# Residual-stage PE changes: row broadcast by transpose, fp32 clock-keeping matmuls on the first weights, and a later place for the last weight split

A Trainium2 kernel in raw Bass, reviewed for correctness before it was run.

## The reference

~~~python
import math
import jax, jax.numpy as jnp
from jax import lax
import numpy as np
D_MODEL = 1024
BATCH = 1
SEQ = 1024
DEPTH = 2
SSM_HEADS = 16
SSM_HEAD_DIM = 64
SSM_INNER = SSM_HEADS * SSM_HEAD_DIM
SSM_GROUPS = 2
SSM_STATE = 128
SSM_CONV = 5
SSM_CHUNK = 128
SSM_XBC = SSM_INNER + 2 * SSM_GROUPS * SSM_STATE
POOL_WIDTH = D_MODEL
POOL_WINDOWS = (2, 4, 8, 16)
POOL_GROUP = POOL_WIDTH // len(POOL_WINDOWS)
EVEN_IN = SSM_INNER + SSM_XBC + 2 * SSM_HEADS + POOL_WIDTH
EVEN_MIX = SSM_INNER + POOL_WIDTH
ATT_HEADS = 8
ATT_HEAD_DIM = 64
ATT_BLOCK = 128
REL_BUCKETS = 32
REL_MAX_DIST = 128
FF = 2816
FF_CONV = 3
EPS = 1e-6
N_EVEN = (DEPTH + 1) // 2
N_ODD = DEPTH // 2
kernel_name = 'hybrid_ssd_pool_diffattn_encoder'
def rmsnorm(x, g):
    xf = x.astype(jnp.float32)
    y = xf * lax.rsqrt(jnp.mean(xf * xf, axis=-1, keepdims=True) + EPS)
    return (y * g.astype(jnp.float32)).astype(x.dtype)
def dwconv(x, w, b):
    width = w.shape[0]
    y = lax.conv_general_dilated(
        x, w[:, None, :].astype(x.dtype), window_strides=(1,),
        padding=[(width // 2, width // 2)],
        dimension_numbers=('NWC', 'WIO', 'NWC'),
        feature_group_count=x.shape[-1])
    return y + b.astype(x.dtype)
def segsum_exp(a):
    cs = jnp.cumsum(a, axis=-1)
    diff = cs[..., :, None] - cs[..., None, :]
    t = a.shape[-1]
    mask = jnp.tril(jnp.ones((t, t), dtype=bool))
    return jnp.exp(jnp.where(mask, diff, -jnp.inf))
def ssd_scan(x, dt, A, Bm, Cm):
    b, l, h, p = x.shape
    g, n = Bm.shape[-2:]
    r = h // g
    L = SSM_CHUNK
    c = l // L
    xd = (x * dt[..., None]).reshape(b, c, L, g, r, p)
    Bc = Bm.reshape(b, c, L, g, n)
    Cc = Cm.reshape(b, c, L, g, n)
    a = (dt * A).reshape(b, c, L, g, r).transpose(0, 3, 4, 1, 2)
    a_cs = jnp.cumsum(a, axis=-1)
    Lmat = segsum_exp(a)
    y_diag = jnp.einsum('bclgn,bcsgn,bgrcls,bcsgrp->bclgrp', Cc, Bc, Lmat, xd)
    decay_states = jnp.exp(a_cs[..., -1:] - a_cs)
    states = jnp.einsum('bclgn,bgrcl,bclgrp->bcgrpn', Bc, decay_states, xd)
    states = jnp.concatenate([jnp.zeros_like(states[:, :1]), states], axis=1)
    decay_chunk = segsum_exp(jnp.pad(a_cs[..., -1], ((0, 0), (0, 0), (0, 0), (1, 0))))
    states = jnp.einsum('bgrzc,bcgrpn->bzgrpn', decay_chunk, states)[:, :-1]
    y_off = jnp.einsum('bclgn,bcgrpn,bgrcl->bclgrp', Cc, states, jnp.exp(a_cs))
    return (y_diag + y_off).reshape(b, l, h, p)
def multiscale_pool(u):
    bsz, s, _ = u.shape
    cs = jnp.pad(jnp.cumsum(u.astype(jnp.float32), axis=1), ((0, 0), (1, 0), (0, 0)))
    pos = jnp.arange(s)
    outs = []
    for gi, w in enumerate(POOL_WINDOWS):
        lo = jnp.clip(pos - w // 2, 0, s)
        hi = jnp.clip(pos - w // 2 + w, 0, s)
        seg = cs[:, :, gi * POOL_GROUP:(gi + 1) * POOL_GROUP]
        cnt = (hi - lo).astype(jnp.float32)
        outs.append((seg[:, hi] - seg[:, lo]) / cnt[None, :, None])
    mean = jnp.concatenate(outs, axis=-1)
    return (mean - u.astype(jnp.float32)).astype(u.dtype)
def even_mixer(h, w_in, conv_w, conv_b, dt_bias, a_log, d_skip, ssm_norm, pool_w, pool_scale, w_out):
    bsz, s, _ = h.shape
    proj = h @ w_in
    z, xbc, dt_raw, u = jnp.split(
        proj, [SSM_INNER, SSM_INNER + SSM_XBC, SSM_INNER + SSM_XBC + 2 * SSM_HEADS], axis=-1)
    xbc = jax.nn.silu(dwconv(xbc, conv_w, conv_b))
    xs, Bm, Cm = jnp.split(xbc, [SSM_INNER, SSM_INNER + SSM_GROUPS * SSM_STATE], axis=-1)
    xs = xs.astype(jnp.float32).reshape(bsz, s, SSM_HEADS, SSM_HEAD_DIM)
    Bm = Bm.astype(jnp.float32).reshape(bsz, s, SSM_GROUPS, SSM_STATE)
    Cm = Cm.astype(jnp.float32).reshape(bsz, s, SSM_GROUPS, SSM_STATE)
    dt = jax.nn.softplus(dt_raw.astype(jnp.float32) + dt_bias.astype(jnp.float32).reshape(-1))
    dt_f, dt_b = dt[..., :SSM_HEADS], dt[..., SSM_HEADS:]
    A = -jnp.exp(a_log.astype(jnp.float32))
    flip = lambda t: jnp.flip(t, axis=1)
    y_f = ssd_scan(xs, dt_f, A[0], Bm, Cm)
    y_b = flip(ssd_scan(flip(xs), flip(dt_b), A[1], flip(Bm), flip(Cm)))
    y = y_f + y_b + xs * d_skip.astype(jnp.float32)[:, None]
    y = y.reshape(bsz, s, SSM_INNER)
    y = rmsnorm(y * jax.nn.silu(z.astype(jnp.float32)), ssm_norm).astype(h.dtype)
    pg = multiscale_pool(u).reshape(bsz, s, len(POOL_WINDOWS), POOL_GROUP)
    yp = jnp.einsum('bsgc,gcd->bsgd', pg, pool_w).reshape(bsz, s, POOL_WIDTH) * pool_scale
    return jnp.concatenate([y, yp.astype(h.dtype)], axis=-1) @ w_out
def t5_bucket(rel):
    half = REL_BUCKETS // 2
    max_exact = half // 2
    ret = (rel > 0).astype(jnp.int32) * half
    n = jnp.abs(rel)
    nf = jnp.maximum(n, 1).astype(jnp.float32)
    large = max_exact + (jnp.log(nf / max_exact) / math.log(REL_MAX_DIST / max_exact)
                         * (half - max_exact)).astype(jnp.int32)
    large = jnp.minimum(large, half - 1)
    return ret + jnp.where(n < max_exact, n, large)
def odd_mixer(h, w_qkv, lam_q1, lam_k1, lam_q2, lam_k2, subln, w_o, rel_table, layer_idx):
    bsz, s, _ = h.shape
    H, dh = ATT_HEADS, ATT_HEAD_DIM
    q, k, v = jnp.split(h @ w_qkv, 3, axis=-1)
    q = q.reshape(bsz, s, H, 2, dh)
    k = k.reshape(bsz, s, H, 2, dh)
    v = v.reshape(bsz, s, H, 2 * dh)
    lam_init = 0.8 - 0.6 * math.exp(-0.3 * layer_idx)
    f32 = jnp.float32
    lam = (jnp.exp(jnp.sum(lam_q1.astype(f32) * lam_k1.astype(f32)))
           - jnp.exp(jnp.sum(lam_q2.astype(f32) * lam_k2.astype(f32))) + lam_init)
    nblk = s // ATT_BLOCK
    qb = jnp.moveaxis(q.reshape(bsz, nblk, ATT_BLOCK, H, 2, dh), 1, 0)
    kpos = jnp.arange(s)
    scale = dh ** -0.5
    def block(args):
        qi, i = args
        qpos = i * ATT_BLOCK + jnp.arange(ATT_BLOCK)
        bias = rel_table[t5_bucket(kpos[None, :] - qpos[:, None])]
        bias = bias.transpose(2, 0, 1).astype(f32)
        sc = jnp.einsum('bqhmd,bkhmd->bhmqk', qi, k).astype(f32) * scale + bias[None, :, None]
        p = jax.nn.softmax(sc, axis=-1)
        a = p[:, :, 0] - lam * p[:, :, 1]
        return jnp.einsum('bhqk,bkhe->bqhe', a.astype(v.dtype), v)
    o = lax.map(block, (qb, jnp.arange(nblk)))
    o = jnp.moveaxis(o, 0, 1).reshape(bsz, s, H, 2 * dh)
    o = rmsnorm(o, subln) * (1.0 - lam_init)
    return o.reshape(bsz, s, H * 2 * dh) @ w_o
def conv_glu(h, w_up, conv_w, conv_b, w_down):
    gate, val = jnp.split(h @ w_up, 2, axis=-1)
    gate = dwconv(gate, conv_w, conv_b)
    return (jax.nn.silu(gate) * val) @ w_down
def setup_inputs(seed: int = 0) -> dict:
    key = jax.random.key(seed)
    ks = iter(jax.random.split(key, 40))
    nrm = lambda shape, sc: jax.random.normal(next(ks), shape, jnp.float32) * sc
    D = D_MODEL
    x = nrm((BATCH, SEQ, D), 1.0)
    c = nrm((BATCH, D), 1.0)
    norm_g = 1.0 + nrm((DEPTH, 4, D), 0.05)
    w_ada = nrm((DEPTH, D, 6 * D), 0.5 * D ** -0.5)
    b_ada = nrm((DEPTH, 6 * D), 0.02)
    e_w_in = nrm((N_EVEN, D, EVEN_IN), D ** -0.5)
    e_conv_w = nrm((N_EVEN, SSM_CONV, SSM_XBC), SSM_CONV ** -0.5)
    e_conv_b = nrm((N_EVEN, SSM_XBC), 0.02)
    dt0 = jnp.exp(jax.random.uniform(next(ks), (N_EVEN, 2, SSM_HEADS), jnp.float32,
                                     math.log(1e-3), math.log(1e-1)))
    e_dt_bias = dt0 + jnp.log(-jnp.expm1(-dt0))
    e_a_log = jnp.log(jax.random.uniform(next(ks), (N_EVEN, 2, SSM_HEADS), jnp.float32, 1.0, 16.0))
    e_d_skip = 1.0 + nrm((N_EVEN, SSM_HEADS), 0.1)
    e_ssm_norm = 1.0 + nrm((N_EVEN, SSM_INNER), 0.05)
    e_pool_w = nrm((N_EVEN, len(POOL_WINDOWS), POOL_GROUP, POOL_GROUP), POOL_GROUP ** -0.5)
    e_pool_scale = 1.0 + nrm((N_EVEN, POOL_WIDTH), 0.1)
    e_w_out = nrm((N_EVEN, EVEN_MIX, D), EVEN_MIX ** -0.5)
    o_w_qkv = nrm((N_ODD, D, 3 * D), D ** -0.5)
    o_lam_q1 = nrm((N_ODD, ATT_HEAD_DIM), 0.1)
    o_lam_k1 = nrm((N_ODD, ATT_HEAD_DIM), 0.1)
    o_lam_q2 = nrm((N_ODD, ATT_HEAD_DIM), 0.1)
    o_lam_k2 = nrm((N_ODD, ATT_HEAD_DIM), 0.1)
    o_subln = 1.0 + nrm((N_ODD, 2 * ATT_HEAD_DIM), 0.05)
    o_w_o = nrm((N_ODD, D, D), D ** -0.5)
    rel_table = nrm((REL_BUCKETS, ATT_HEADS), 0.5)
    f_w_up = nrm((DEPTH, D, 2 * FF), D ** -0.5)
    f_conv_w = nrm((DEPTH, FF_CONV, FF), FF_CONV ** -0.5)
    f_conv_b = nrm((DEPTH, FF), 0.02)
    f_w_down = nrm((DEPTH, FF, D), FF ** -0.5)
    return {'x': x, 'c': c, 'norm_g': norm_g, 'w_ada': w_ada, 'b_ada': b_ada,
            'e_w_in': e_w_in, 'e_conv_w': e_conv_w, 'e_conv_b': e_conv_b,
            'e_dt_bias': e_dt_bias, 'e_a_log': e_a_log, 'e_d_skip': e_d_skip,
            'e_ssm_norm': e_ssm_norm, 'e_pool_w': e_pool_w, 'e_pool_scale': e_pool_scale,
            'e_w_out': e_w_out, 'o_w_qkv': o_w_qkv, 'o_lam_q1': o_lam_q1, 'o_lam_k1': o_lam_k1,
            'o_lam_q2': o_lam_q2, 'o_lam_k2': o_lam_k2, 'o_subln': o_subln, 'o_w_o': o_w_o,
            'rel_table': rel_table, 'f_w_up': f_w_up, 'f_conv_w': f_conv_w,
            'f_conv_b': f_conv_b, 'f_w_down': f_w_down}
def reference(x, c, norm_g, w_ada, b_ada, e_w_in, e_conv_w, e_conv_b, e_dt_bias, e_a_log,
              e_d_skip, e_ssm_norm, e_pool_w, e_pool_scale, e_w_out, o_w_qkv, o_lam_q1,
              o_lam_k1, o_lam_q2, o_lam_k2, o_subln, o_w_o, rel_table, f_w_up, f_conv_w,
              f_conv_b, f_w_down):
    cs = jax.nn.silu(c)
    for i in range(DEPTH):
        mod = (cs @ w_ada[i] + b_ada[i])[:, None, :]
        shift1, scale1, gate1, shift2, scale2, gate2 = jnp.split(mod, 6, axis=-1)
        hm = rmsnorm(x, norm_g[i, 0]) * (1.0 + scale1) + shift1
        if i % 2 == 0:
            e = i // 2
            out = even_mixer(hm, e_w_in[e], e_conv_w[e], e_conv_b[e], e_dt_bias[e], e_a_log[e],
                             e_d_skip[e], e_ssm_norm[e], e_pool_w[e], e_pool_scale[e], e_w_out[e])
        else:
            o = i // 2
            out = odd_mixer(hm, o_w_qkv[o], o_lam_q1[o], o_lam_k1[o], o_lam_q2[o], o_lam_k2[o],
                            o_subln[o], o_w_o[o], rel_table, i)
        x = x + gate1 * rmsnorm(out, norm_g[i, 1])
        hf = rmsnorm(x, norm_g[i, 2]) * (1.0 + scale2) + shift2
        x = x + gate2 * rmsnorm(conv_glu(hf, f_w_up[i], f_conv_w[i], f_conv_b[i], f_w_down[i]),
                                norm_g[i, 3])
    return x
_drawn_inputs = setup_inputs
def setup_inputs(seed=0):
    import zlib
    import numpy as np
    out = dict(_drawn_inputs(seed))
    spreads = {}
    factors = {'e_conv_b': 7.799,
     'e_d_skip': 6.274,
     'e_ssm_norm': 4.872,
     'o_lam_q2': 3.059,
     'o_subln': 3.936,
     'f_conv_b': 7.906}
    for name, (base, spread) in spreads.items():
        noise = np.random.default_rng([zlib.crc32(name.encode()), seed]).standard_normal(out[name].shape)
        drawn = base * np.exp(spread * noise) if base else spread * noise
        out[name] = __import__('jax').numpy.asarray(drawn.astype(out[name].dtype))
    for name, factor in factors.items():
        out[name] = (out[name] * factor).astype(out[name].dtype)
    return out
~~~

## The kernel before

This version passed the check below.

Parts that the change does not touch are left out, as marked.

~~~python
from contextlib import ExitStack
import numpy as np
import concourse.bass as bass
from concourse import mybir
P = 128
SEQ = 1024
D = 1024
KT = D // P
CH = SEQ // P
HALF = 512
SSM_HEADS, SSM_HEAD_DIM, SSM_GROUPS, SSM_STATE = 16, 64, 2, 128
HPG = SSM_HEADS // SSM_GROUPS
SSM_XBC = 1024 + 2 * SSM_GROUPS * SSM_STATE
POOL_WINDOWS = (2, 4, 8, 16)
ATT_HEADS, ATT_DH = 8, 64
FF = 2816
EPS = 1e-6
LAM_INIT = 0.8 - 0.6 * float(np.exp(-0.3))
MASKED = -float(2 ** 100)
STRIP = 2048 - P
F32 = mybir.dt.float32
F32R = mybir.dt.float32r
ALU = mybir.AluOpType
ACT = mybir.ActivationFunctionType
ds = bass.ds
P_BADA, P_C, P_SSMN, P_PSC, P_SUBLN = 0, 96, 104, 112, 120
P_NG, P_CW = 0, 64
P_FCW, P_FCB, P_CB = 0, 66, 110
U_DT, U_U, U_XS, U_Z = 0, 1, 9, 21
U_OUTB, U_OUTA = 29, 37
U_FFN0, U_ATT, U_WO, U_FFN1 = 45, 53, 77, 85
PAIR_LAG = 2
ADA_START, ADA_XS, ADA_Z, ADA_END = 8, 24, 34, 48
ADA_PE, ADA_DVE = (0, 1, 2, 4), (3, 5, 6, 7)
ADA_IN_XS = (1, 1, 1, 1, 1, 0, 1, 1, 1, 1, 1, 0)
def build(nc, io, out):
    ctx = ExitStack()
    with ctx:
        base = (nc.sbuf_base + 31) // 32 * 32
        KB = 1024
        def at(name, kb, shape, dt=F32):
            return nc.alloc_sbuf_tensor_at(name, shape, dt, offset=base + int(kb * KB))
        def sem(name):
            return ctx.enter_context(nc.semaphore(name))
        X = at("x_res", 0, [P, KT, SEQ])
# ... lines 46 to 51 left out
        AR = 120
        w_f = at("w_first", AR, [P, 2, 1024])
        sq_sum = at("square_sum", AR + 36.25, [P, SEQ])
        sq = at("squares", AR + 40.5, [P, 2, SEQ])
        O = at("mix_out", AR + 49, [P, KT, SEQ])
# ... lines 57 to 64 left out
        CPW = 1028
        cp = at("conv_in", AR + 64, [P, 2, CPW])
        ca = at("conv_acc", AR + 72.25, [P, 2, SEQ])
        UPW = 1040
# ... lines 69 to 75 left out
        MS = AR + 82
        ident = at("ident", MS, [P, P])
        ones = at("ones", MS + 0.5, [P, P])
        par = at("params", MS + 1, [P, 4, P])
# ... lines 80 to 82 left out
        std = at("std", MS + 3.6875, [P, 8])
        rs = at("rstd", MS + 3.75, [P, 8])
        eps = at("eps", MS + 3.8125, [P, 8])
        lamv = at("lam_v", MS + 3.875, [P, 8])
        ada_r = [at("ada_part0", AR + 80.25, [P, 256]), at("ada_part1", MS + 4.25, [P, 256])]
        nlam = at("neg_lam", MS + 3.9375, [P, 8])
        NR = ADA_END - ADA_START
        pick = at("pick_row", MS + 5.25, [P, 2 * NR - 1])
        SHIFTS = ((0, 3), (1, 0), (1, 3))
# ... lines 92 to 94 left out
        pG = ctx.enter_context(nc.psum_tensor("psum_gemm", [P, 2, 1024], F32))
        pM = ctx.enter_context(nc.psum_tensor("psum_misc", [P, 2, 1024], F32))
        def scratch(name, shape):
            return nc.dram_tensor(name, shape, F32, kind="Internal").ap()
# ... lines 99 to 108 left out
        X_OUT, X_BACK = 32, 48
# ... lines 110 to 128 left out
        s_resV = sem("residual_added")
        s_hf, s_pair, s_wf = sem("unnormed_done"), sem("first_pair_step"), sem("w_first_loaded")
        s_raw = sem("unnormed_copied")
        s_small = sem("dve_steps_done")
        AT_FIRST, AT_KQ = (15, 23), 19
# ... lines 134 to 149 left out
        def split_hi(act, u0, i=0):
# ... lines 151 to 154 left out
            act.activation(w_hi[:, s], w_raw[:, s], ACT.Copy).then_inc(s_hi, 1)
        def split_lo(dve, u0, i=0):
            s = u0 % 2
            dve.wait_ge(s_hi, u0 + 1 + 2 * i)
# ... lines 159 to 174 left out
        KIND = "xOOXOXOXO"
        add_p = [sum({"x": 0, "O": 0, "X": 0}[c] for c in KIND[:e]) for e in range(10)]
        add_v = [sum({"x": KT - 1, "O": KT - 1, "X": KT - 1}[c] for c in KIND[:e]) for e in range(10)]
        splits = [sum(KIND[f] in "xX" or f == 1 for f in range(e)) for e in range(10)]
        LO_POOL = 5
        def o_squares_act(act, e, ready):
            for k in range(KT):
                ready(k)
                if k >= 3:
                    act.wait_ge(s_addV, add_v[e] + k - 2)
                act.activation(sq[:, k % 2] if k else sq_sum[:], O[:, k], ACT.Square).then_inc(s_sq, 1)
        def o_square_dve(dve, e, k):
            dve.wait_ge(s_sq, KT * e + k + 1)
            if k >= 2:
                dve.wait_ge(s_addV, add_v[e] + k - 1)
            dve.tensor_tensor(sq_sum[:], sq_sum[:], sq[:, k % 2], ALU.add).then_inc(s_addV, 1)
        def x_squares_act(act, ready):
            for k in range(KT):
                ready(k)
                act.activation(O[:, k], X[:, k], ACT.Square).then_inc(s_sq, 1)
        def add_squares(eng, e, dst, src, added):
            eng.wait_ge(s_sq, KT * e + max(dst, src) + 1)
            eng.tensor_tensor(O[:, dst], O[:, dst], O[:, src], ALU.add).then_inc(added, 1)
        def sums_pe(pe, tile, first=True, last=True):
            for c in range(CH):
                mm = pe.matmul(pM[:, 1, c:c + 1], tile[:, c * P:(c + 1) * P], ones[:, 0:1],
                               start=(first and c == 0), stop=last, skip_group_check=True)
            if last:
                mm.then_inc(s_squ, 1)
        def rows_slot(e):
            return int(e in (1, 5))
        def rows_pe(pe, e):
            pe.wait_ge(s_rs, e + 1)
            for c in range(CH):
                last = pe.matmul(pM[:, rows_slot(e), c * P:(c + 1) * P], rs[:, c:c + 1].to_broadcast([P, P]), ident[:],
                                 start=True, stop=True)
            last.then_inc(s_R, 1)
        def std_act(act, e):
            act.wait_ge(s_squ, e + 1)
            act.activation(std[:, 0:8], pM[:, 1, 0:8], ACT.Sqrt, bias=eps[:, 0:1], scale=1.0 / D).then_inc(s_std, 1)
        def rstd_dve(dve, e):
            dve.wait_ge(s_std, e + 1)
            dve.reciprocal(rs[:, 0:8], std[:, 0:8]).then_inc(s_rs, 1)
        def scale_dve(dve, e, src, a):
            dve.wait_ge(s_R, e + 1)
            for k in range(KT):
                dve.scalar_tensor_tensor(O[:, k], src[:, k], a(k), pM[:, rows_slot(e)], ALU.mult, ALU.mult).then_inc(s_t1, 1)
                yield k
        def res_v(e, k):
            return KT * (e // 2 - 1) + k + 1
        def shift_pe(pe, e, u, x):
            s = (u + x) % 2
            pe.wait_ge(s_lo, u + x + 1)
            for w in (w_hi, w_lo):
                for k in range(KT):
                    mm = pe.matmul(pG[:, 0, 2 * x:2 * x + 2], w[:, s, k * P:(k + 1) * P],
                                   bhl[:, e // 2 - 1, k], start=(w is w_hi and k == 0), stop=(w is w_lo and k == KT - 1),
                                   skip_group_check=True)
            mm.then_inc(s_used, 1)
        def shift_act(act, u):
            act.wait_ge(s_used, u + 2)
            act.activation(cv[:].rearrange("p x b -> p (x b)"), pG[:, 0, 0:4], ACT.Copy)
        def shift_dve(dve, e):
            dve.wait_ge(s_hf, KT * (e // 2 - 1) + 1)
            dve.tensor_tensor(c_in[:], cv[:, :, 0], cv[:, :, 1], ALU.add).then_inc(s_small, 1)
        def unnormed_pe(pe, e, dst):
            n = e // 2 - 1
            pe.wait_ge(s_wf, 32 * (n + 1))
            def unit(k, x):
                for h in range(2):
                    c = slice(h * HALF, (h + 1) * HALF)
                    mm = pe.matmul(dst(x)[:, c], w_f[:, x, k * P:(k + 1) * P], Hf[:, k, c], start=(k == 0), stop=(k == KT - 1))
                if x == 1:
                    mm.then_inc(s_pair, 1)
            for k in range(KT):
                pe.wait_ge(s_hf, KT * n + k + 1)
                unit(k, 0)
                if k == KT - 1:
                    rows_pe(pe, e + 1)
                unit(k, 1)
                if k == KT - 2:
                    pe.wait_ge(s_addV, add_v[e + 2])
                    sums_pe(pe, O[:, 0])
        def load_first(sp, e, u, srcs):
            sp.wait_ge(s_used, u)
            if e == 2:
                sp.wait_ge(s_eva, 8)
            for x in range(2):
                sp.dma_start(w_f[:, x, :].rearrange("p (k c) -> p k c", k=KT), srcs[x]).then_inc(s_wf, 16)
        def keep_clock_pe(pe, e, n):
            o = (pM if e == 2 else pG)[:, 1, HALF:]
            for _ in range(n):
                pe.matmul(o, Hh[:, 0, 0:P], Hh[:, 0, 0:HALF], start=True, stop=True)
        def residual(who, eng, e, g, a=None, u=None):
            last = e == 8
            n = KT * (e // 2 - 1)
            if who == "pe":
                if e == 2:
                    eng.wait_ge(s_eva, 7)
                if not last:
                    shift_pe(eng, e, u, 0)
                keep_clock_pe(eng, e, 8)
                eng.wait_ge(s_addV, add_v[e + 1])
                sums_pe(eng, sq_sum)
                keep_clock_pe(eng, e, 3)
                rows_pe(eng, e)
                if not last:
                    keep_clock_pe(eng, e, 6)
                    shift_pe(eng, e, u, 1)
            elif who == "act":
                std_act(eng, e)
                if not last:
                    shift_act(eng, u)
                    for k in range(KT):
                        eng.wait_ge(s_resV, res_v(e, k))
                        eng.activation(Hf[:, k], X[:, k], ACT.Copy, scale=a(k)).then_inc(s_hf, 1)
                        eng.activation(O[:, k], X[:, k], ACT.Square).then_inc(s_sq, 1)
            elif who == "dve":
                rstd_dve(eng, e)
                for k in scale_dve(eng, e, O, g):
                    eng.wait_ge(s_t1, KT * e + k + 1)
                    eng.tensor_tensor(X[:, k], X[:, k], O[:, k], ALU.add).then_inc(s_resV, 1)
                if not last:
                    shift_dve(eng, e)
                    for k in range(1, KT):
                        if k > 1:
                            eng.wait_ge(s_addV, add_v[e + 1] + k - 1)
                        add_squares(eng, e + 1, 0, k, s_addV)
        def lo_pool(n):
            return LO_POOL if n < 1 else 0
        lo_base = [sum(KT - lo_pool(m) for m in range(n)) for n in range(6)]
        def norm(who, eng, e, src, a, b, between=None, after_first=None):
            between = between or (lambda eng: None)
            n = splits[e]
            np = lo_pool(n)
            def lo(k, done):
                eng.wait_ge(s_nh, KT * n + k + 1)
                if b and who == "pool":
                    eng.wait_ge(s_nt, k + 1)
                if b and who == "dve":
                    i = eng.scalar_tensor_tensor(Hl[:, k], O[:, k], b(k), Hh[:, k].bitcast(F32), ALU.add, ALU.subtract)
                else:
                    i = eng.tensor_tensor(Hl[:, k], O[:, k], Hh[:, k].bitcast(F32), ALU.subtract)
# ... lines 318 to 437 left out
        def sp_program(sp):
# ... lines 439 to 470 left out
            sp.dma_start(pool_w[:], io["e_pool_w"][0].rearrange("g (k p) d -> p (g k) d", p=P)).then_inc(s_pconst, 16)
            sp.dma_start(edge[:], io["pool_edge"].rearrange("(o g) e -> o g e", o=1).to_broadcast([P, 4, 16])
                         ).then_inc(s_pconst, 16)
            load_unit(sp, 2, 0, unit_src(w_in, 0, 8, in_cols(2), P))
# ... lines 475 to 487 left out
        def stream_rest(sp):
# ... lines 489 to 492 left out
            pairs(U_OUTB + 2, 6, lambda j: unit_src(w_out, 8, 8, (j + 2) * P, P))
            pairs(U_OUTA, 8, lambda j: unit_src(w_out, 0, 8, j * P, P))
            ffn_stream(sp, 0, U_FFN0)
            wq = io["o_w_qkv"][0]
# ... lines 497 to 506 left out
            for j in range(8):
                if j == 4:
                    sp.wait_ge(s_xsp, X_BACK + 16)
                    sp.wait_ge(s_ol, 2 * KT)
                    sp.dma_start(X[:], x_dram.rearrange("k p s -> p k s")).then_inc(s_xsp, 16)
                load_unit(sp, U_WO + j, 0, unit_src(io["o_w_o"][0], 0, 8, j * P, P))
            ffn_stream(sp, 1, U_FFN1)
        def ffn_stream(sp, layer, u0):
            L = layer
# ... lines 516 to 597 left out
        def setup_pool(pool):
            pool.memset(ident[:], 0.0).then_inc(s_ident, 1)
            pool.memset(ones[:], 1.0).then_inc(s_ident, 1)
            pool.memset(eps[:], EPS).then_inc(s_ident, 1)
            pool.memset(pick[:], 0.0).then_inc(s_ident, 1)
            pool.wait_ge(s_ident, 4)
            pool.memset(pick[:, NR - 1:NR], 1.0).then_inc(s_ident, 1)
            pool.affine_select(out=ident[:], in_=ident[:], compare_op=ALU.not_equal, fill=1.0, base=0,
                               pattern=[[-1, P]], channel_multiplier=1).then_inc(s_ident, 1)
            pool.wait_ge(s_fc, 4)
            pool.dma_start(f_dram, frow[:]).then_inc(s_fs, 16)
            pool.wait_ge(s_small, 1)
        PR = (121, 124, 122, 66)
        def setup_pe(pe):
            pe.wait_ge(s_ident, 6)
            pe.wait_ge(s_par, 16 * 11)
            for t in range(4):
                last = pe.transpose(pM[:, 0, t * P:t * P + PR[t]], rows[0:PR[t], t, :], ident[0:PR[t], 0:PR[t]])
            last.then_inc(s_parT, 1)
            pe.wait_ge(s_lam, 1)
# ... lines 618 to 623 left out
            for j in range(KT):
# ... lines 625 to 630 left out
                for c in range(CH):
                    last = pe.transpose(pG[:, j % 2, c * P:(c + 1) * P], xin[:, c, j * P:(j + 1) * P], ident[:])
                last.then_inc(s_xT, 1)
            pe.wait_ge(s_cs, 1)
# ... lines 635 to 686 left out
        def first_mods_dve(dve):
            ada_dve(dve, ADA_DVE[1])
            ada_dve(dve, ADA_DVE[2])
            for u in range(2):
                split_lo(dve, u)
            ada_dve(dve, ADA_DVE[3])
            dve.wait_ge(s_red, ADA_START)
# ... lines 694 to 926 left out
        LOAD_A = 3
# ... lines 928 to 930 left out
        OUTA_LAG = 2
# ... lines 932 to 959 left out
        BS = at("B_S", AR + 48, [P, CH, 256])
# ... lines 961 to 985 left out
        E_ = at("decays", 32, [P, 2, 2, SEQ])
        W_ = at("chunk_weights", 48, [P, 4, SEQ])
# ... lines 988 to 1011 left out
        NC_CONST = 14
        def z_tile(j):
            return cp[:, j % 2, 0:SEQ] if j < 4 else z_out[:, j % 2]
        def ssd_loads(pool):
            pool.wait_ge(s_silu, 12)
            pool.dma_start(dtT[:], dt_dram).then_inc(s_sdl, 16)
            pool.dma_start(dskip[:], io["e_d_skip"].to_broadcast([P, 16])).then_inc(s_sdl, 16)
            pool.dma_start(dtb[:], io["e_dt_bias"].rearrange("a b c -> a (b c)").to_broadcast([P, 32])).then_inc(s_sdl, 16)
            pool.dma_start(alog[:], io["e_a_log"].rearrange("a b c -> a (b c)").to_broadcast([P, 32])).then_inc(s_sdl, 16)
        def ssd_consts(pool):
            for x in range(2):
# ... lines 1023 to 1042 left out
            pool.tensor_copy(maskR[:], mask[:]).then_inc(s_sc, 1)
            pool.tensor_copy(identR[:], ident[:]).then_inc(s_sc, 1)
            pool.tensor_copy(selR[:], sel[:]).then_inc(s_sc, 1)
            assert n + 3 == NC_CONST
        def xs_turn(pe, c):
# ... lines 1048 to 1052 left out
            for j in range(KT):
                last = pe.transpose(pM[:, 0, j * P:(j + 1) * P], xbc[:, j, c * P:(c + 1) * P], ident[:])
            last.then_inc(s_xst[c % 2], 1)
        def dt_turn(pe):
            pe.wait_ge(s_sdl, 64)
            for c in range(CH):
                last = pe.transpose(pM[:, 1, c * 32:(c + 1) * 32], dtT[:, c * P:(c + 1) * P], ident[0:32, 0:32])
            last.then_inc(s_bt, 1)
        def cumsum_pe(pe):
# ... lines 1062 to 1068 left out
        def cs_rows_pe(pe):
            pe.wait_ge(s_csc, 3)
            for c in range(CH):
                last = pe.transpose(pM[0:32, 0, c * P:(c + 1) * P], csS[:, c], ident[:])
            last.then_inc(s_cs2, 1)
        def scores_pe(pe, g):
# ... lines 1075 to 1078 left out
        def b_turn(pe, h):
            pe.wait_ge(s_gm, h + 1)
            for c in range(4 * h, 4 * h + 4):
                for g in range(2):
                    o = (c % 4) * 256 + g * P
                    last = pe.transpose(pM[:, 1 - h, o:o + P], xbc[:, 8 + g, c * P:(c + 1) * P], ident[:])
            last.then_inc(s_bt, 1)
        def xs_copy(act, c):
# ... lines 1087 to 1104 left out
        def softplus_dve(dve, part):
# ... lines 1106 to 1111 left out
            if part == 0:
                dve.wait_ge(s_bt, 1)
                then(dve.tensor_tensor(v3, pM[:, 1, 0:256].rearrange("p (c h) -> p c h", c=CH),
                                       dtb[:].rearrange("p (o h) -> p o h", o=1).to_broadcast([P, CH, 32]), ALU.add))
                then(dve.scalar_tensor_tensor(ax, v, -1.0, v, ALU.mult, ALU.max))
                return
# ... lines 1118 to 1128 left out
            dve.wait_ge(s_spe, 2)
            na = alog[:].rearrange("p (o h) -> p o h", o=1).to_broadcast([P, CH, 32])
            then(dve.scalar_tensor_tensor(aS[:], dtS[:], -1.0, na, ALU.mult, ALU.mult))
            assert sp_n[0] == 17, sp_n
            dve.tensor_scalar(lnd[:], dtS[:], 1e-37, None, ALU.max).then_inc(s_lndt, 1)
        FWD, BWD = slice(0, 16), slice(16, 32)
# ... lines 1135 to 1158 left out
        def diag_pe(pe):
# ... lines 1160 to 1175 left out
            for h in range(SSM_HEADS):
                for d in range(2):
# ... lines 1178 to 1183 left out
                    for n in range(8 if h < 2 else 1):
                        pe.matmul(pG[:, d, n % 2 * HALF:(n % 2 + 1) * HALF], identR[:],
                                  maskR[:, d:d + 1].to_broadcast([P, 4, P]), start=True, stop=True)
                    if h == d == 0:
                        pe.wait_ge(s_T2l, 1)
                    for n in range(2):
                        pe.matmul(pG[:, d, n * HALF:(n + 1) * HALF], selR[:, hd:hd + 1].to_broadcast([64, P]),
                                  T2[:, n * HALF:(n + 1) * HALF], start=True, stop=False)
                    for n in range(2):
                        o = pG[:, d, n * HALF:(n + 1) * HALF]
                        last = pe.matmul(o, identR[:], maskR[:, d:d + 1].to_broadcast([P, 4, P]), start=False, stop=True)
                    last.then_inc(s_dif[d], 1)
                if h == 0:
# ... lines 1197 to 1254 left out
        def heads_of(t, c, d):
            return t[:, c, 16 * d:16 * d + 16].rearrange("p (h o) -> p h o", o=1).to_broadcast([P, 16, 64])
        def as_heads(ap):
            return ap.rearrange("p (h q) -> p h q", h=16)
# ... lines 1259 to 1344 left out
        def off_dve(dve):
# ... lines 1346 to 1348 left out
            for t in range(CH):
                for d in range(2):
# ... lines 1351 to 1354 left out
                    if d and t:
                        split_lo(dve, U_OUTB + t + 1)
                    if t >= 1:
                        dve.wait_ge(s_off[d], t)
# ... lines 1359 to 1369 left out
                    elif t == 0:
                        dve.wait_ge(s_Sp[d], 1)
                        dve.tensor_copy(st[:, d], pG[:, 0]).then_inc(s_st[d], 1)
            split_lo(dve, U_OUTB + CH + 1)
        acc_in = at("acc_in", AR, [P, KT, SEQ])
        row_f = at("row_factor", AR + 32, [P, SEQ])
# ... lines 1376 to 1379 left out
        def outa_pe(pe):
            def turn(j):
# ... lines 1382 to 1388 left out
                for c in range(CH):
                    last = pe.transpose(pM[:, j % 2, c * P:(c + 1) * P], yS[:, c, j * P:(j + 1) * P], ident[:])
                last.then_inc(s_yt, 1)
            def unit(j, ks):
                mm = gemm_tile(pe, U_OUTA + j, outa_ps(j), rh=Hh, rl=Hl, ks=ks)
                if ks[-1] == KT - 1:
                    mm.then_inc(s_used, 1)
            ready = normed(pe, 1)
            turn(0)
            turn(1)
            pe.wait_ge(s_lo, U_OUTA + 2)
            pe.wait_ge(s_evb, 8)
            for step in range(KT + OUTA_LAG):
# ... lines 1402 to 1408 left out
                if step == KT - 1:
                    pe.wait_ge(s_yz, KT)
                    pe.wait_ge(s_addV, add_v[2])
                    sums_pe(pe, sq_sum)
            pe.wait_ge(s_lo, U_OUTA + 3)
            unit(2, range(0, 3))
            rows_pe(pe, 1)
            unit(2, range(3, KT))
            for j in range(3, 8):
                pe.wait_ge(s_lo, U_OUTA + j + 1)
                pe.wait_ge(s_t1, KT + j - 2)
                unit(j, range(KT))
        def outa_act(act):
            act.wait_ge(s_used, U_OUTA)
            for k in range(KT):
                act.wait_ge(s_yz, k + 1)
                act.activation(Hh[:, k], O[:, k], ACT.Copy, scale=ssm_norm(k)).then_inc(s_nh, 1)
                act.activation(zT[:, k] if k else sq_sum[:], O[:, k], ACT.Square).then_inc(s_sq, 1)
            split_hi(act, U_OUTA + 2)
            std_act(act, 1)
            act.wait_ge(s_addV, add_v[2])
            act.dma_start(X[:], x_dram.rearrange("k p s -> p k s")).then_inc(s_xsp, 16)
            split_hi(act, U_OUTA + 3)
            act.wait_ge(s_R, 2)
            act.activation(row_f[:], pM[:, 1], ACT.Copy).then_inc(s_rowc, 1)
            def ready(j):
                act.wait_ge(s_used, U_OUTA + j + 1)
                if j >= 2:
                    split_hi(act, U_OUTA + j + 2)
                act.wait_ge(s_eva, j + 1)
            o_squares_act(act, 2, ready)
        def outa_dve(dve):
            def gate(j):
                if j in (0, LOAD_A):
                    dve.wait_ge(s_ypl[j > 0], 32)
                if j == 3:
                    dve.wait_ge(s_accs, 128)
                dve.wait_ge(s_yt, j + 1)
                dve.tensor_tensor(O[:, j], pM[:, j % 2], zT[:, j], ALU.mult).then_inc(s_yz, 1)
            def lo(k):
                dve.wait_ge(s_nh, KT + k + 1)
                dve.scalar_tensor_tensor(Hl[:, k], O[:, k], ssm_norm(k), Hh[:, k].bitcast(F32), ALU.mult, ALU.subtract
                                         ).then_inc(s_nlV, 1)
            def square(k):
                dve.wait_ge(s_sq, KT + k + 1)
                if k >= 2:
                    dve.wait_ge(s_addV, add_v[1] + k - 1)
                dve.tensor_tensor(sq_sum[:], sq_sum[:], zT[:, k], ALU.add).then_inc(s_addV, 1)
            gate(0)
            gate(1)
            for k in range(KT):
                lo(k)
                if k + 2 < KT:
                    gate(k + 2)
                if k:
                    square(k)
            split_lo(dve, U_OUTA + 2)
            rstd_dve(dve, 1)
            split_lo(dve, U_OUTA + 3)
            dve.wait_ge(s_rowc, 1)
            for j in range(8):
                dve.wait_ge(s_used, U_OUTA + j + 1)
                dve.tensor_tensor(O[:, j], outa_ps(j), row_f[:], ALU.mult).then_inc(s_t1, 1)
                dve.wait_ge(s_t1, KT + j + 1)
                if j in (0, LOAD_A):
                    dve.wait_ge(s_ypl[j > 0], 48)
                dve.tensor_tensor(O[:, j], O[:, j], acc_in[:, j], ALU.add).then_inc(s_eva, 1)
                if j >= 2:
                    split_lo(dve, U_OUTA + j + 2)
                if j:
                    o_square_dve(dve, 2, j)
        def outa_pool(pool):
            pool.wait_ge(s_yt, KT)
            load_tiles(pool, acc_in, acc_dram)
        STD = 4
        PAIRS = 22 - STD
        RING_UP = 7 * PAIRS
        PIECES = ([(x, q) for q in range(6) for x in (0, 1)] + [(u, q) for u in range(2, 8) for q in range(6)]
                  + [(x, q) for q in range(6) for x in (8, 9)] + [(u, q) for u in range(10, 15) for q in range(6)]
                  + [(15, q) for q in (4, 5, 0, 1, 2, 3)])
        RING = RING_UP + len(PIECES)
        def piece_k(q):
            return 2 if q == 5 else 4
        def unit_end(u):
            return RING_UP + max(m for m, piece in enumerate(PIECES) if piece[0] == u)
        def res_step(r):
            n, k = divmod(r, 22)
            return 168 + k // 4 if n else 121 + k // 2 + (k >= 20)
        def res_lo_done(L, r):
            return (s_rlV, s_rlP)[r % 2], 22 * L + r // 2 + 1
        gp = at("gate_in", AR + 32, [P, SEQ + 2])
        gp_b = at("gate_in_b", AR + 8, [P, SEQ + 2])
        gc = at("gate_act", AR + 36.25, [P, SEQ])
        v_raw = at("value_raw", AR + 40.5, [P, SEQ])
        val = at("value", AR + 28, [P, SEQ])
        raw_b = at("pair_raw", AR + 40.5, [P, 2, 1024])
        S12 = at("w_sums12", 108, [P, 2, HALF])
        S34 = at("w_sums34", 116, [P, 2, HALF])
        s1_t = at("p1_snap", 104, [P, HALF])
        u2_t = at("u2", 106, [P, HALF])
        u3_t = at("u3", 112, [P, HALF])
        Ah = at("ring_hi", AR, [P, 7, HALF], F32R)
        Al = at("ring_lo", AR + 14, [P, 7, HALF], F32R)
        T1h, T1l, T2h, T2l = (at(n, 8 * i, [P, 4, HALF], F32R) for i, n in enumerate(("t1_hi", "t1_lo", "t2_hi", "t2_lo")))
        OR = at("mix_out_r", AR + 49, [P, KT, SEQ], F32R)
        LO_, HI_ = slice(0, HALF), slice(HALF, SEQ)
# ... lines 1515 to 1531 left out
        START = {id(s): n for s, n in ((s_wh, 32), (s_wl, 16), (s_pp, 16), (s_cb, 16), (s_mul, 16), (s_th, 2), (s_rh, 4),
# ... lines 1533 to 1537 left out
        LAG = 2
# ... lines 1539 to 1593 left out
        BANKS = dict(a=pG[:, 0, 0:HALF], b=pG[:, 0, HALF:SEQ], c=pG[:, 1, 0:HALF], d=pG[:, 1, HALF:SEQ], e=pM[:, 0, 0:HALF])
        def down_bank(u):
            return (pM[:, 1, 0:HALF], pM[:, 1, HALF:SEQ], pM[:, 0, HALF:SEQ])[u % 3]
        def x_turn(pe, n):
# ... lines 1598 to 1603 left out
            for c in range(CH):
                last = pe.transpose(pG[:, n % 2, c * P:(c + 1) * P], X[:, n, c * P:(c + 1) * P], ident[:])
            last.then_inc(s_xT, 1)
        def x_copy(act, n):
            ge(act, s_xT, KT + n + 1)
            act.activation(x_t[:, n], pG[:, n % 2].rearrange("p (c q) -> p c q", c=CH), ACT.Copy).then_inc(s_xC, 1)
        def gate_row_pe(pe):
            ge(pe, s_xC, 2 * KT)
            for k in range(KT):
                last = pe.matmul(pG[:, 0, k * P:(k + 1) * P], coef[:, 7, k:k + 1].to_broadcast([P, P]), ident[:],
                                 start=True, stop=True)
            last.then_inc(s_R, 1)
# ... lines 1616 to 1700 left out
        def ffn_early_dve(dve, u0):
            for x in range(2):
                split_lo(dve, u0 + 2 + x)
        def ffn_first_act(act, L, u0):
            ge(act, s_init, 10 + 4 * L)
# ... lines 1706 to 1801 left out
        def ffn_dve(dve, L, u0):
# ... lines 1803 to 1857 left out
            first()
            split_lo(dve, u0 + 4)
            conv_rest(0)
            ffn_pads_b_dve(dve)
            split_lo(dve, u0 + 5)
            dve.tensor_tensor(dbias[:], mods[:, L * 48 + 28:L * 48 + 32], mods[:, L * 48 + 24:L * 48 + 28], ALU.subtract
                              ).then_inc(s_tr, 1)
# ... lines 1865 to 1870 left out
            t_sum(1, O[:, 4:8, HI_], O[:, 0:4, HI_])
            split_lo(dve, u0 + 6)
            gated(1)
            t_sum(2, O[:, 4:8, LO_], O[:, 4:8, HI_])
# ... lines 1875 to 1877 left out
            conv(2)
            split_lo(dve, u0 + 7)
            ge(dve, s_th, 10 * L + 1)
            dve.tensor_tensor(T1l[:], O[:, 0:4, HI_], T1h[:].bitcast(F32), ALU.subtract).then_inc(s_tlO, 1)
# ... lines 1882 to 1937 left out
        def finish(dve, c):
# ... lines 1939 to 1945 left out
            ge(dve, s_std, 8 + c + 1)
            dve.reciprocal(rs[:, c:c + 1], std[:, c:c + 1]).then_inc(s_rs, 1)
            ge(dve, s_t1, KT * 8 + c + 1)
            ge(dve, s_rs, 8 + c + 1)
            dve.scalar_tensor_tensor(O[:, c].rearrange("p (k q) -> p k q", k=KT), o_g[:].rearrange("p (k q) -> p k q", k=KT),
                                     rs[:, c:c + 1], x_t[:, :, c], ALU.mult, ALU.add).then_inc(s_fin, 1)
        def ffn_pool(pool, L):
            for p in range(PAIRS):
# ... lines 1954 to 2002 left out
        NB = ATT_HEADS * CH
        QM = 18
        O_STD, O_STEP = 2, 4
# ... lines 2006 to 2048 left out
        def att_early_dve(dve):
            split_lo(dve, U_ATT + 2)
            split_lo(dve, U_ATT + 3)
            dve.wait_ge(s_small, AT_KQ)
            dve.tensor_scalar(c_in[:, 1:2], c_in[:, 1:2], -ATT_DH ** -0.5, None, ALU.mult).then_inc(s_small, 1)
        def att_pe(pe):
# ... lines 2055 to 2089 left out
            def step(src, done, reader, value):
                if last_T[0]:
                    pe.wait_ge(*last_T[0])
                for c in range(CH):
                    mm = pe.transpose(pG[:, 1, c * P:(c + 1) * P], src(c), ident[:])
                mm.then_inc(done, 1)
                last_T[0] = (reader, value)
# ... lines 2097 to 2232 left out
        def att_dve(dve):
# ... lines 2234 to 2282 left out
            for j in range(2):
                dve.wait_ge(s_kqh, 2 * j + 2)
                i = (2, 0)[j]
                dve.scalar_tensor_tensor(qk[0][i + 1][:], t_kq[j][:], c_in[:, j:j + 1], qk[0][i][:].bitcast(F32), ALU.add,
                                         ALU.subtract).then_inc(s_kql, 2)
            split_lo(dve, U_ATT + 4)
            add_bias(0)
            v_lo(0)
            add_bias(1)
            combine(0)
            for g in range(-1, NB):
# ... lines 2294 to 2304 left out
                if e and e[2]:
                    split_lo(dve, U_ATT + 3 * e[0] + e[1] + 2)
                if g >= 0 and g % CH == CH - 1 and g + 1 < NB:
                    v_lo((g + 1) // CH)
# ... lines 2309 to 2317 left out
        def att_pool(pool):
# ... lines 2319 to 2326 left out
            for h in range(ATT_HEADS):
                pool.wait_ge(s_ors, h + 1)
                pool.tensor_tensor(o_t[:, h % 2], o_t[:, h % 2],
                                   o_rs[:, h % 2].rearrange("p (c o) -> p c o", o=1).to_broadcast([P, CH, P]), ALU.mult
                                   ).then_inc(s_of, 1)
                if h + 2 < ATT_HEADS:
# ... lines 2333 to 2337 left out
                if h == 5:
                    pool.wait_ge(s_used, U_WO)
                    pool.wait_ge(s_os, 96)
                    pool.dma_start(o_raw[:, 0:6], o_dram[0:6].rearrange("k p s -> p k s")).then_inc(s_ord[0], 16)
# ... lines 2342 to 2344 left out
        LAST = ATT_HEADS - 1
        def wo_pe(pe):
            pe.wait_ge(s_add, 2 * NB)
            def unit(j, ks):
                if ks[0] == 0:
                    pe.wait_ge(s_lo, U_WO + j + 1)
                    if j >= 2:
                        pe.wait_ge(s_eva, 8 + j - 1)
                return gemm_tile(pe, U_WO + j, pM[:, j % 2], rh=Hh, rl=Hl, ks=ks,
                                 k_wait=(lambda k: pe.wait_ge(s_ol, KT + k + 1)) if j == 0 else None)
            unit(0, range(0, LAST))
            pe.wait_ge(s_of, ATT_HEADS)
            pe.wait_ge(s_aTl, NB)
            for c in range(CH):
                mm = pe.transpose(pG[:, 1, c * P:(c + 1) * P], o_t[:, LAST % 2, c], ident[:])
            mm.then_inc(s_oT, 1)
            unit(0, range(LAST, KT)).then_inc(s_used, 1)
            for j in range(1, 8):
                unit(j, range(KT)).then_inc(s_used, 1)
        def wo_act(act):
            act.wait_ge(s_oT, ATT_HEADS)
            act.activation(Hh[:, LAST], pG[:, 1], ACT.Copy, scale=nlam[:, 4:5]).then_inc(s_oh, 1)
            def ready(j):
                act.wait_ge(s_used, U_WO + j + 1)
                split_hi(act, U_WO + j + 2)
                act.wait_ge(s_eva, 8 + j + 1)
            o_squares_act(act, 6, ready)
        def wo_dve(dve):
            dve.wait_ge(s_oh, 2 * KT)
            dve.scalar_tensor_tensor(Hl[:, LAST], pG[:, 1], nlam[:, 4:5], Hh[:, LAST].bitcast(F32), ALU.mult, ALU.subtract
                                     ).then_inc(s_ol, 1)
            for j in range(8):
                dve.wait_ge(s_used, U_WO + j + 1)
                dve.tensor_copy(O[:, j], pM[:, j % 2]).then_inc(s_eva, 1)
                split_lo(dve, U_WO + j + 2)
                if j:
                    o_square_dve(dve, 6, j)
        def out_sp(sp):
            y = out[0].rearrange("(c p) d -> p c d", p=P)
            for c in range(CH):
                sp.wait_ge(s_fin, c + 1)
                sp.dma_start(y[:, c], O[:, c]).then_inc(s_out, 16)
            sp.wait_ge(s_out, 16 * CH)
        def program(who, e):
            def do(fs):
                if fs.get(who):
                    fs[who](e)
            do(dict(pool=setup_pool, pe=setup_pe, act=setup_act, dve=setup_dve))
            norm(who, e, 0, X, a_of(0), mod_of(0, 0),
                 dict(pool=None, pe=ada_first_pe, act=first_split_act, dve=first_mods_dve)[who])
            do(dict(pool=inproj_pool, pe=inproj_pe, act=inproj_act, dve=inproj_dve))
            do(dict(pool=diag_pool, pe=diag_pe, act=diag_act, dve=diag_dve))
            do(dict(pool=off_pool, pe=off_pe, act=off_act, dve=off_dve))
            do(dict(pool=outa_pool, pe=outa_pe, act=outa_act, dve=outa_dve))
            if who == "dve":
                ffn_pads_dve(e, 0)
                e.wait_ge(s_xsp, X_BACK)
            residual(who, e, 2, lambda k: coef[:, 1, k:k + 1], a_of(2), U_FFN0)
            do(dict(pe=lambda e: ffn_first_pe(e, 0, U_FFN0)))
            do(dict(act=lambda e: ffn_early_act(e, U_FFN0), dve=lambda e: ffn_early_dve(e, U_FFN0)))
            norm(who, e, 3, X, a_of(2), mod_of(0, 3),
                 after_first=dict(act=lambda e: ffn_first_act(e, 0, U_FFN0)).get(who))
            do(dict(pe=lambda e: ffn_pe(e, 0, U_FFN0), act=lambda e: ffn_act(e, 0, U_FFN0),
                    dve=lambda e: ffn_dve(e, 0, U_FFN0)))
            if who == "pool":
                ffn_pool(e, 0)
            if who == "dve":
                e.wait_ge(s_xf, 32)
            residual(who, e, 4, lambda k: coef[:, 3, k:k + 1], a_of(4), U_ATT)
            do(dict(pe=att_first_pe))
            do(dict(act=att_early_act, dve=att_early_dve))
# ... lines 2416 to 2446 left out
_INS = ['x', 'c', 'norm_g', 'w_ada', 'b_ada', 'e_w_in', 'e_conv_w', 'e_conv_b', 'e_dt_bias', 'e_a_log', 'e_d_skip',
# ... lines 2448 to 2462 left out
def kernel(**inputs):
# ... lines 2464 to 2467 left out
    for name, a in [(n, inputs[n]) for n in _INS] + list(shape_tables().items()):
        a = np.ascontiguousarray(a)
        arrays[f"in_{name}"] = a
        io[name] = nc.dram_tensor(f"in_{name}", a.shape, mybir.dt.from_np(a.dtype), kind="ExternalInput").ap()
    out = nc.dram_tensor("out_0", (1, SEQ, D), F32, kind="ExternalOutput").ap()
# ... lines 2473 to 2476 left out
~~~

## The change

The change shortens the serial stretch between a block's output norm and the next projection. The reciprocal-norm row is now spread over the partitions by PE transposes against the identity instead of full fp32 matmuls. The filler matmuls before the second shift product are dropped. Two fp32 fillers on the freshly loaded `w_f` run after that product, so it is issued sooner and the array stays busy. In the two output projections, the last low-part weight split on DVE moves behind the final square accumulation, so the sum of squares reaches PE sooner.

~~~diff
--- before.py
+++ after.py
@@ -205,10 +205,9 @@
             return int(e in (1, 5))
         def rows_pe(pe, e):
             pe.wait_ge(s_rs, e + 1)
             for c in range(CH):
-                last = pe.matmul(pM[:, rows_slot(e), c * P:(c + 1) * P], rs[:, c:c + 1].to_broadcast([P, P]), ident[:],
-                                 start=True, stop=True)
+                last = pe.transpose(pM[:, rows_slot(e), c * P:(c + 1) * P], rs[:, c:c + 1].to_broadcast([P, P]), ident[:])
             last.then_inc(s_R, 1)
         def std_act(act, e):
             act.wait_ge(s_squ, e + 1)
             act.activation(std[:, 0:8], pM[:, 1, 0:8], ACT.Sqrt, bias=eps[:, 0:1], scale=1.0 / D).then_inc(s_std, 1)
@@ -278,10 +277,12 @@
                 sums_pe(eng, sq_sum)
                 keep_clock_pe(eng, e, 3)
                 rows_pe(eng, e)
                 if not last:
-                    keep_clock_pe(eng, e, 6)
                     shift_pe(eng, e, u, 1)
+                    eng.wait_ge(s_wf, 32 * (e // 2))
+                    for _ in range(2):
+                        eng.matmul((pM if e == 2 else pG)[:, 1, HALF:], w_f[:, 0, 0:P], w_f[:, 0, 0:HALF], start=True, stop=True)
             elif who == "act":
                 std_act(eng, e)
                 if not last:
                     shift_act(eng, u)
@@ -1472,12 +1473,13 @@
                 dve.wait_ge(s_t1, KT + j + 1)
                 if j in (0, LOAD_A):
                     dve.wait_ge(s_ypl[j > 0], 48)
                 dve.tensor_tensor(O[:, j], O[:, j], acc_in[:, j], ALU.add).then_inc(s_eva, 1)
-                if j >= 2:
+                if 2 <= j < 7:
                     split_lo(dve, U_OUTA + j + 2)
                 if j:
                     o_square_dve(dve, 2, j)
+            split_lo(dve, U_OUTA + 9)
         def outa_pool(pool):
             pool.wait_ge(s_yt, KT)
             load_tiles(pool, acc_in, acc_dram)
         STD = 4
@@ -2375,11 +2377,13 @@
                                      ).then_inc(s_ol, 1)
             for j in range(8):
                 dve.wait_ge(s_used, U_WO + j + 1)
                 dve.tensor_copy(O[:, j], pM[:, j % 2]).then_inc(s_eva, 1)
-                split_lo(dve, U_WO + j + 2)
+                if j < 7:
+                    split_lo(dve, U_WO + j + 2)
                 if j:
                     o_square_dve(dve, 6, j)
+            split_lo(dve, U_WO + 9)
         def out_sp(sp):
             y = out[0].rearrange("(c p) d -> p c d", p=P)
             for c in range(CH):
                 sp.wait_ge(s_fin, c + 1)
~~~

## The check

The check is the build for the chip, then a run in the instruction-level simulator with its race detector on. The run must end, and the outputs must be finite and agree with the reference within bounds. The ways it can end:

A. it passes
B. a data race: two accesses to the same memory (SBUF, PSUM or DRAM) that nothing orders, a PSUM bank conflict among them
C. a semaphore race: a wait that different increments can meet, or an increment or clear that is not ordered with a wait and can change what the wait sees
D. deadlock or hang: instructions wait on each other for ever, whether the build finds the cycle, the simulator stops, or the run times out
E. NaN or inf turns up in an output or on the way
F. wrong values: finite, but they differ from the reference by more than the check allows
G. a read of memory that was never written or still holds another tile's data, or an access out of bounds
H. the build refuses the kernel: no space, an operand or instruction that the hardware rules do not allow, or a check of the builder such as low-precision accumulation
I. the chip stops the program with an error

## The review, before the run

**Row broadcast.** The old form computed out[m,n] = Σk rs[k,c]·I[k,n] = rs[n,c]. A transpose of `rs[:, c:c+1].to_broadcast([P, P])` has in[n,m] = rs[n,c], so out[m,n] is also rs[n,c].
- Input, identity and PSUM output are all fp32, as in the existing `pe.transpose(pM[0:32, 0, ...], csS[:, c], ident[:])`.
- The Trainium skill's TensorE page describes PE transpose as in.T @ identity. The broadcast operand therefore stays on the stationary side, where the old matmul already had a step of 0.
- The target slices, `wait_ge(s_rs, e + 1)` and the single `s_R` increment on the last of eight are unchanged.
- The written bits raise no problem. The old matmuls also restarted these banks, and no accumulation is open in them.
- The leftover doubt is whether the builder accepts a step-0 transpose input. No line in view shows another one.

**Filler bank.** The new fillers write `(pM if e == 2 else pG)[:, 1, HALF:]`, the same bank that `keep_clock_pe` already writes earlier in the same residual.
- For e=2, DVE reads `pM[:, rows_slot(e)]`, which is slot 0. The sums lie in `pM[:, 1, 0:8]`, a different bank, and ACT has read them before `s_rs`.
- For e=4 and 6, `shift_act` may be reading `pG[:, 0, 0:4]` at the same time. That is a different bank from the last half of `pG[:, 1]`.
- For e=6, the readers of the `wo_pe` transpose in `pG[:, 1]` are closed by `s_ol` before unit 0 finishes.
- Later writes to the bank by `unnormed_pe` are on PE in program order and start with `start=(k == 0)`.

**Filler operands.** `wait_ge(s_wf, 32 * (e // 2))` gives 32, 64 and 96. `unnormed_pe` waits for `32 * (n + 1)` with n = e//2 − 1, which is the same. Each `load_first` adds two increments of 16, so both halves of `w_f` have landed. Later overwriters of `w_f` must already wait for the unnormed matmuls, which come after the fillers on PE.

**Deadlock on `s_wf`.** `load_first` waits for `s_used >= u`, and for `s_eva >= 8` when e=2. Assuming the calls pass the block's first unit, `s_used` reaches 45 for U_FFN0 when the last `outa_pe` unit finishes. The wait comes after `shift_pe(..., 1)`, so both shift increments have also been issued. It only moves ahead of two matmuls that signal nobody. The hidden `ffn_first_pe` and `att_first_pe` would have to signal something before `unnormed_pe` for this to close a cycle.

**Removed fillers.** `keep_clock_pe(eng, e, 6)` carried no semaphore. `shift_pe` still waits for `s_lo >= u + 2`, and its PSUM is still read by ACT after `s_used >= u + 2`.

**Moved splits.** In `outa_dve`, j=2..6 split units 39..45, except that 39 and 40 were already done before the loop; counted exactly, j=2..6 give U_OUTA+4..U_OUTA+8 = 41..45. The tail gives 46, so each unit is split once and in order. In `wo_dve`, j=0..6 give 79..85 and the tail gives 86.
- The last `o_square_dve` waits for ACT's eighth square. Before it, ACT needs `split_hi` of 46 or 86 and `s_eva`, neither of which needs the tail split.
- ACT's `s_addV` wait at k=7 is `add_v[e] + 5`, met by DVE's j=5 trip.
- `shift_pe(x=0)` needs `s_lo >= 46`, which is unit 45, split at j=6.
- `shift_pe(x=1)` needs 47. DVE runs the tail split before `rstd_dve`, and PE passes `rows_pe` only after that.
- The early FFN splits of 47 and 48 still follow. No wait in view uses `s_addV` as proof that the tail split is done.

**Numerics.** The broadcast row is as exact as before, and filler results are never read.

Least trust: the transpose with a broadcast input in `rows_pe`, then the hidden callers around the earlier `s_wf` wait.

A 86, B 4, C 1, D 3, E 1, F 2, G 1, H 2, I 0

Forecast: A

## The result

The version passed the check. It also gave the right result on a Trainium2 chip.

## An earlier try

An earlier version of this change failed with a data race:

~~~text
RaceCondition: Single-core race (core 0)
WRITE(h_unnormed_52) without proper synchronization with prior op READ(h_hi_50) which is PE instruction #3011, but this WRITE is only synchronized with PE instructions through #3005.
Prior Instruction I-4842 :  PE Matmult out=[dt.float32@psum_misc_set+1536:[[2048, 128], [1, 512]]] in=[dt.float32r@h_hi_50_set:[[8192, 128], [1, 512]], dt.float32r@h_hi_50_set:[[8192, 128], [1, 128]]] start_tensor_calc=True stop_tensor_calc=True tile_size=(128, 128) tile_position=(0, 0) 
Current Instruction I-16959 : ACT Activation wait:S[residual_added]>=1 out=[dt.float32@h_unnormed_52_set:[[8192, 128], [1, 1024]]] in=[dt.float32@x_res_49_set:[[8192, 128], [1, 1024]], 0, dt.float32@coef_81_set+16:[[64, 128], [1, 1]], 0] func=ActivationFunctionType.Copy  update:S[unnormed_done]++1
~~~

From that version to this one:

~~~diff
--- before.py
+++ after.py
@@ -228,19 +228,19 @@
                 for k in range(KT):
                     mm = pe.matmul(pG[:, 0, 2 * x:2 * x + 2], w[:, s, k * P:(k + 1) * P],
                                    bhl[:, e // 2 - 1, k], start=(w is w_hi and k == 0), stop=(w is w_lo and k == KT - 1),
                                    skip_group_check=True)
             mm.then_inc(s_used, 1)
         def shift_act(act, u):
             act.wait_ge(s_used, u + 2)
             act.activation(cv[:].rearrange("p x b -> p (x b)"), pG[:, 0, 0:4], ACT.Copy)
         def shift_dve(dve, e):
-            dve.wait_ge(s_hf, KT * (e // 2 - 1) + 2)
+            dve.wait_ge(s_hf, KT * (e // 2 - 1) + 1)
             dve.tensor_tensor(c_in[:], cv[:, :, 0], cv[:, :, 1], ALU.add).then_inc(s_small, 1)
         def unnormed_pe(pe, e, dst):
             n = e // 2 - 1
             pe.wait_ge(s_wf, 32 * (n + 1))
             def unit(k, x):
                 for h in range(2):
                     c = slice(h * HALF, (h + 1) * HALF)
                     mm = pe.matmul(dst(x)[:, c], w_f[:, x, k * P:(k + 1) * P], Hf[:, k, c], start=(k == 0), stop=(k == KT - 1))
                 if x == 1:
@@ -272,26 +272,27 @@
                     eng.wait_ge(s_eva, 7)
                 if not last:
                     shift_pe(eng, e, u, 0)
                 keep_clock_pe(eng, e, 8)
                 eng.wait_ge(s_addV, add_v[e + 1])
                 sums_pe(eng, sq_sum)
                 keep_clock_pe(eng, e, 3)
                 rows_pe(eng, e)
                 if not last:
-                    keep_clock_pe(eng, e, 6)
                     shift_pe(eng, e, u, 1)
+                    eng.wait_ge(s_wf, 32 * (e // 2))
+                    for _ in range(2):
+                        eng.matmul((pM if e == 2 else pG)[:, 1, HALF:], w_f[:, 0, 0:P], w_f[:, 0, 0:HALF], start=True, stop=True)
             elif who == "act":
                 std_act(eng, e)
                 if not last:
+                    shift_act(eng, u)
                     for k in range(KT):
-                        if k == 1:
-                            shift_act(eng, u)
                         eng.wait_ge(s_resV, res_v(e, k))
                         eng.activation(Hf[:, k], X[:, k], ACT.Copy, scale=a(k)).then_inc(s_hf, 1)
                         eng.activation(O[:, k], X[:, k], ACT.Square).then_inc(s_sq, 1)
             elif who == "dve":
                 rstd_dve(eng, e)
                 for k in scale_dve(eng, e, O, g):
                     eng.wait_ge(s_t1, KT * e + k + 1)
                     eng.tensor_tensor(X[:, k], X[:, k], O[:, k], ALU.add).then_inc(s_resV, 1)
                 if not last:
~~~

## Which parts matter

Each of these was run through the same check:

- the change without its part at lines 209 to 210 (from `last = pe.matmul(pM[:, rows_slot(e), c * P:(c + 1) * P], rs[:, c:c + 1`) of the kernel before: passed the check
- the change without its part at lines 282 to 284 (from `keep_clock_pe(eng, e, 6)`) of the kernel before: passed the check
- the change without its part at lines 1476 to 1476 (from `if j >= 2:`) of the kernel before: failed with a data race ("RaceCondition: Single-core race (core 0) / READ(w_raw_53) without proper synchronization with prior op WRITE(w_raw_53) that updates w_loaded0 to 400, but this READ only waited on w_loaded0 >= 384. The prior op is SDMA packets on HWDGE queue of SP (qSPDynamicHW) engines 0,1,2,3,4,5,6,7,8,9,10,11,12,13,14,15 (#117 on engine 0). / Prior Instruction I-434 :  SP DMACopy wait:S[w_lo_done]>=47 out=[dt.float32@w_raw_53_set:[[2048, 128], [128, 8], [1, 128]]] in=[dt.float32@in_f_w_up_set+2944:[[5632, 128], [720896, 8], [1, 128]]] queue=qSPDynamicHW mode=Copy oob_i")

## Why

Three places carry the risk: the memory that filler matmuls read, the count of weight splits, and the new early reads of `w_f`.

**Filler operands.** `keep_clock_pe` reads `Hh[:, 0, ...]`. The race report shows that ACT's write of `h_unnormed` clashes with that read of `h_hi`, so the two overlap in memory.

The earlier try kept `keep_clock_pe(eng, e, 6)` after `rows_pe` and ran `shift_act` only at `k == 1`. For e=2, `res_v(2, 0)` is 1. ACT's first write to `Hf` therefore waited only for `residual_added` >= 1. That chain leads back through DVE to `s_R`, which `rows_pe` raises before the six fillers. The report agrees: the write was synchronized with PE through #3005 and the read was #3011, six later. The output `psum_misc` at +1536 is `pM[:, 1, HALF:]`, the e=2 bank.

The passing version closes this twice. `shift_act(eng, u)` stands before the k loop and waits for `act.wait_ge(s_used, u + 2)`, which `shift_pe(eng, e, u, 1)` raises after every `Hh` filler. The two fillers after that point read `w_f`, so that wait need not cover them. Keeping the old six fillers also passed, since they sit before `shift_pe(..., 1)`. `Hh` fillers placed after `shift_pe(..., 1)` would again lie outside the wait; not run.

Moving `shift_act` first also fits `shift_dve`. One `s_hf` increment now comes after the `cv` copy on ACT, so `KT * (e // 2 - 1) + 1` is enough. In the earlier order two were needed.

**Split count.** In `outa_dve`, trips j=2..6 split units 41..45, and the tail `split_lo(dve, U_OUTA + 9)` splits 46. Unit u raises the count to u + 1, so unit 46 brings `w_lo_done` to 47.

The run with the old `if j >= 2:` failed. Its numbers fit the tail split staying in, so that unit 46 was split twice:
- The SP load waits for `w_lo_done` >= 47, which the first split of 46 meets.
- Its source offset 2944 is 2816 + 128, the second value column block. That fits U_FFN0 + 3 = 48, the next unit in slot 0.
- It raises `w_loaded0` to 400 = 25 × 16, the 25th even unit. The read had waited only for 384, which covers unit 46.

Nothing thus ordered the second split's read of `w_raw` with the load of unit 48 over it. The guard `2 <= j < 7` prevents this. The like guard in `wo_dve` follows the same count, 79..85 and then 86; its removal was not run.

**The later split does not block.** PE's order is `shift_pe` x=0 (needs unit 45, split at j=6), the sums (need only `s_addV`), `rows_pe`, then x=1 (needs unit 46). DVE runs the tail split before `rstd_dve`, and nothing in front of the tail waits for it.

**Reads of `w_f`.** The fillers wait for 32, 64 and 96, the same values as `pe.wait_ge(s_wf, 32 * (n + 1))` in `unnormed_pe`. The data must stay in place until `unnormed_pe` reads it, so an earlier read adds no overwriter. For e=2, `acc_in` shares address AR with `w_f`, and `sp.wait_ge(s_eva, 8)` holds the load until the last `acc_in` tile has been added. A smaller `s_wf` count could have let the fillers read during the load; not run.

**Row transpose.** The build accepted the broadcast input and the values passed. The old matmul form also passed, so the result does not hang on this part. Whether the two forms agree bit for bit is not shown.

Speed is not settled by anything above.

## On a chip

The chip run gave right values, but no timing is shown, so whether fewer fillers and a transposed row make the kernel faster is open. The Trainium skill's TensorE page says transposes do not count as PE-busy in the way matmuls do for the clock gate, so the effect on the array's clock needs a measurement.

## The review in hindsight

The forecast was right. The deciding step was "so each unit is split once and in order", with 41..45 and 46 counted out; the left-out run shows that exactly this count holds the change up. The comparison of `s_wf` counts with `unnormed_pe` was also sound.

On the removed fillers, stopping at "carried no semaphore" was enough, since taking out a reader that signals nobody removes no ordering. Placing such fillers is another matter, as the earlier try shows: `keep_clock_pe` reads `Hh`, and where six of them follow `rows_pe`, `shift_act`'s wait on `s_used` is the line that orders them with ACT's writes to `Hf`. The allocations that show the overlap are left out, so missing the overlap itself is no fault.

The least trust went to the transpose, while the runs show the split guard to be the fragile place. The split paragraph also first states "units 39..45" before correcting itself.

## What to carry to other kernels

Treat a filler matmul as a reader: find which signal it or a later matmul on its engine raises on completing, and check that every later writer of its operands, under any aliased name, waits for that signal. When a step that releases a ring slot moves out of a loop, count that each unit is still processed once, because a second pass reads the slot after the first pass has freed it for the next load. When a copy moves relative to the increments that announce it, recount the threshold its reader uses.
